# A change to a kernel

A Trainium2 kernel in Tile for eight cores. Each change is traced through the code before it is run; then its result is given, and at the end why.

## The inputs

From the reference program:

~~~python
D_MODEL = 1024
BATCH = 1
SEQ = 512
DEPTH = 2
GRID_W = 64
CTX_LEN = 256
N_MIXERS = 2
N_MLA = (DEPTH + 1) // 2
N_HYENA = DEPTH // 2
MLA_HEADS = 16
QK_NOPE = 64
QK_ROPE = 32
QK_DIM = QK_NOPE + QK_ROPE
V_HEAD = 64
Q_LORA = 512
KV_LORA = 256
ROPE_THETA = 10000.0
Q_BLOCK = 128
HY_BANDS = 16
HY_POS_DIM = 1 + 2 * HY_BANDS
HY_FILTER_HIDDEN = 64
HY_DECAY_SLOW = math.log(100.0) / 1.5
HY_DECAY_FAST = math.log(100.0) / 0.3
HY_FILTER_INIT = 0.02
D_FF = 2816
EPS = 1e-6
F32 = jnp.float32
kernel_name = 'hybrid_mla_hyena_prefix_dit'
~~~

The reference program's inputs, by name, type and shape, before any split over the cores:

~~~text
x: bfloat16 [1, 512, 1024]
c: bfloat16 [1, 1024]
ctx: bfloat16 [1, 256, 1024]
c_ctx: bfloat16 [1024]
mod_w: bfloat16 [2, 1024, 6144]
mod_b: bfloat16 [2, 6144]
norm_mix_g: bfloat16 [2, 1024]
norm_ffn_g: bfloat16 [2, 1024]
mla_w_dq: bfloat16 [1, 1024, 512]
mla_g_q: bfloat16 [1, 512]
mla_w_uq: bfloat16 [1, 512, 1536]
mla_w_dkv: bfloat16 [1, 1024, 288]
mla_g_kv: bfloat16 [1, 256]
mla_w_uk: bfloat16 [1, 256, 1024]
mla_w_uv: bfloat16 [1, 256, 1024]
mla_w_o: bfloat16 [1, 1024, 1024]
hy_w_in: bfloat16 [1, 1024, 3072]
hy_b_in: bfloat16 [1, 3072]
hy_conv_w: bfloat16 [1, 3, 3072]
hy_conv_b: bfloat16 [1, 3072]
hy_f_w1: bfloat16 [1, 33, 64]
hy_f_b1: bfloat16 [1, 64]
hy_f_freq1: bfloat16 [1, 64]
hy_f_w2: bfloat16 [1, 64, 64]
hy_f_b2: bfloat16 [1, 64]
hy_f_freq2: bfloat16 [1, 64]
hy_f_w3: bfloat16 [1, 64, 2048]
hy_decay: bfloat16 [1, 1024]
hy_d_bias: bfloat16 [1, 1024]
hy_w_out: bfloat16 [1, 1024, 1024]
hy_b_out: bfloat16 [1, 1024]
ffn_w_up: bfloat16 [2, 1024, 5632]
ffn_conv_w: bfloat16 [2, 3, 5632]
ffn_conv_b: bfloat16 [2, 5632]
ffn_w_down: bfloat16 [2, 2816, 1024]
final_g: bfloat16 [1024]
~~~

## The kernel

This version passes the check below. Parts that the changes do not touch are left out, as marked.

~~~python
import math
import ml_dtypes
import numpy as np
import concourse.bass as bass
from concourse import mybir
BF = mybir.dt.bfloat16
HF = mybir.dt.float16
F32 = mybir.dt.float32
I32 = mybir.dt.int32
ACT = mybir.ActivationFunctionType
ALU = mybir.AluOpType
AX = mybir.AxisListType
GROUP = [list(range(8))]
RANKS = ("core_a", "core_b", "hbm")
L = 512
FF = 352
EPS = 1e-6
SCALE = 1.0 / math.sqrt(96.0)
def input_shard_spec():
    return {
        "x": (None, RANKS, None),
        "ctx": (None, RANKS, None),
        "c": (None, RANKS),
        "c_ctx": (RANKS,),
        "mod_w": (None, RANKS, None),
        "mla_w_uq": (None, None, RANKS),
        "mla_w_uk": (None, None, RANKS),
        "mla_w_uv": (None, None, RANKS),
        "ffn_w_down": (None, RANKS, None),
        "hy_d_bias": (None, RANKS),
        "hy_decay": (None, RANKS),
    }
def _bf(a):
    return np.ascontiguousarray(np.asarray(a, dtype=np.float32).astype(ml_dtypes.bfloat16))
def _f32(a):
    return np.ascontiguousarray(np.asarray(a, dtype=np.float32))
def _rope_table(copies, scale=1.0):
    rows = L // 64
    row = np.repeat(np.arange(rows, dtype=np.float32), 64)
    col = np.tile(np.arange(64, dtype=np.float32), rows)
    half = 16
    inv = (10000.0 ** (-np.arange(0, half, 2, dtype=np.float32) / half)).astype(np.float32)
    ar, ac = row[:, None] * inv, col[:, None] * inv
    ang = np.concatenate([ar, ar, ac, ac], axis=-1)
    sign = np.where(np.arange(32) % 16 < 8, -1.0, 1.0)[:, None]
    cs = [np.cos(ang).T * scale] * copies + [np.sin(ang).T * sign * scale] * copies
    return _f32(np.concatenate(cs, axis=0))
def _pos_features():
    t = np.linspace(0.0, 1.0, L, dtype=np.float32)
    w = (2.0 * math.pi * np.arange(L, dtype=np.float32) / L).astype(np.float32)
    f = np.linspace(1e-4, 15, 16, dtype=np.float32)
    z = np.concatenate([t[:, None], np.cos(w[:, None] * f), -np.sin(w[:, None] * f)], axis=-1)
    return t, _f32(z.T)
def kernel(tc, ins, outs):
    nc = tc.nc
    pid = nc.partition_id()
    V, S, T, G, D = nc.vector, nc.scalar, nc.tensor, nc.gpsimd, nc.sync
    out = outs[0]
    n = np.arange(L, dtype=np.float64)
    ang = 2.0 * np.pi / 1024.0 * np.outer(n, n + 0.5)
    cs_lk = nc.inline_tensor(_bf(np.stack([np.cos(ang), np.sin(ang)])), name="cs_lk")
    cs_kl = nc.inline_tensor(_bf(np.stack([np.cos(ang).T, np.sin(ang).T]) / 32.0), name="cs_kl")
    rope_d = nc.inline_tensor(_rope_table(1), name="rope_d")
    ropeq_d = nc.inline_tensor(_rope_table(2, SCALE), name="ropeq_d")
    tvec, zfeat = _pos_features()
    zhi = _bf(zfeat)
    zf_d = nc.inline_tensor(np.concatenate([zhi, _bf(zfeat - zhi.astype(np.float32))], axis=0), name="zf_d")
    tv_d = nc.inline_tensor(_f32(-tvec.reshape(4, 128).T), name="tv_d")
    id_d = nc.inline_tensor(_bf(np.eye(128)), name="id_d")
    import contextlib
    with contextlib.ExitStack() as st:
        wp = st.enter_context(tc.sbuf_pool(name="wp", bufs=1))
        wk = st.enter_context(tc.sbuf_pool(name="wk", bufs=1))
        ps1 = tc.psum_pool(name="ps1", bufs=1)
        cur = {"p": ps1.__enter__(), "b": 3}
        ET = mybir.EngineType
        st.enter_context(tc.manual_schedule(engines={ET.PE, ET.Activation, ET.DVE, ET.Pool}))
        def sb(shape, dt, name, tag=None, bufs=None, pool=None):
            return (pool or wk).tile(list(shape), dt, name=name, tag=tag or name, bufs=bufs)
        def pt(shape, name, dt=F32, tag="b", bufs=None):
            bufs = bufs or cur["b"]
            return cur["p"].tile(list(shape), dt, name=name, tag=tag, bufs=bufs)
        def gate(load, after):
            tc.add_manual_dep(load.ins, after.ins.name,
                              mybir.DependencyInfo(mybir.DependencyClass.Sync, mybir.DependencyReason.DATA),
                              reason="load phase")
        cT = sb([128, 2], BF, "cT", pool=wp)
        modw = ins["mod_w"]
        mwa = sb([128, 2048], BF, "mwa", pool=wp)
        ident = sb([128, 128], BF, "ident", pool=wp)
        xc = sb([96, 1024], BF, "xc", pool=wp)
        D.dma_start(out=cT[:, 0:1], in_=ins["c"][0].rearrange("(p k) -> p k", k=1))
        S.dma_start(out=xc[0:64, :], in_=ins["x"][0])
        D.dma_start(out=cT[:, 1:2], in_=ins["c_ctx"][:].rearrange("(p k) -> p k", k=1))
        G.dma_start(out=ident[:], in_=id_d[:])
        D.dma_start(out=mwa[:, 0:1024], in_=modw[0, :, 0:1024])
        S.dma_start(out=xc[64:96, :], in_=ins["ctx"][0])
        D.dma_start(out=mwa[:, 1024:2048], in_=modw[0, :, 1024:2048])
        epst = sb([128, 1], F32, "epst")
        V.memset(epst[:], EPS)
        warm = sb([1, 2], F32, "warm")
        S.preload_act_table_set("natural_log_exp_and_others")
        rows2 = sb([118, 128], BF, "rows2", pool=wp)
        G.dma_start(out=rows2[0:96, :], in_=ins["mod_b"][:, :].rearrange("d (m p) -> (d m) p", p=128))
        G.dma_start(out=rows2[96:112, :], in_=ins["norm_mix_g"][:, :].rearrange("d (m p) -> (d m) p", p=128))
        G.dma_start(out=rows2[112:116, :], in_=ins["mla_g_q"][0].rearrange("(m p) -> m p", p=128))
        G.dma_start(out=rows2[116:118, :], in_=ins["mla_g_kv"][0].rearrange("(m p) -> m p", p=128))
        identh = sb([128, 128], HF, "identh", pool=wp)
        rows4 = sb([32, 128], BF, "rows4", pool=wp)
        wdkv = sb([128, 8, 288], BF, "wdkv", pool=wp)
        wdq = sb([128, 8, 512], BF, "wdq", pool=wp)
        rope = sb([128, L], F32, "rope", pool=wp)
        ropek = sb([128, 64], F32, "ropek", pool=wp)
        wuk = sb([128, 2, 128], BF, "wuk", pool=wp)
        wuv = sb([128, 2, 128], BF, "wuv", pool=wp)
        wuq = sb([128, 4, 192], BF, "wuq", pool=wp)
        mwb = sb([128, 4096], BF, "mwb", pool=wp)
        def loads_dkv(after, k):
            ld = D.dma_start(out=wdkv[:, k:k + 4, :], in_=ins["mla_w_dkv"][0].rearrange("(k p) n -> p k n", p=128)[:, k:k + 4, :])
            if after is not None:
                gate(ld, after)
        def loads_latent(after):
            def ld(o, i, q=D):
                gate(q.dma_start(out=o, in_=i), after)
            ld(wdq[:, 0:4, :], ins["mla_w_dq"][0].rearrange("(k p) n -> p k n", p=128)[:, 0:4, :])
            ld(wdq[:, 4:8, :], ins["mla_w_dq"][0].rearrange("(k p) n -> p k n", p=128)[:, 4:8, :])
            ld(ropek[64:128, :], rope_d[:, bass.ds(pid * 64, 64)])
            ld(wuk[:], ins["mla_w_uk"][0].rearrange("(k p) n -> p k n", p=128))
            ld(wuq[:], ins["mla_w_uq"][0].rearrange("(k p) n -> p k n", p=128))
            ld(wuv[:], ins["mla_w_uv"][0].rearrange("(k p) n -> p k n", p=128))
        def loads_q(after):
            gate(D.dma_start(out=rope[:], in_=ropeq_d[:]), after)
        def loads_mwb(after, hh):
                gate(D.dma_start(out=mwb[:, 2048 * hh:2048 * hh + 2048], in_=modw[0, :, 2048 + 2048 * hh:4096 + 2048 * hh]), after)
        wo = sb([128, 8, 1024], BF, "wo", pool=wp)
        rows1 = sb([64, 128], BF, "rows1", pool=wp)
        V.memset(rows1[:], 0.0)
        wup = [sb([128, 8, 2 * FF], BF, f"wup{l}", pool=wp) for l in range(2)]
        wdn = [sb([128, 3, 1024], BF, f"wdn{l}", pool=wp) for l in range(2)]
        tv = sb([128, 4], F32, "tv", pool=wp)
        decb = sb([128, 128], BF, "decb", pool=wp)
        win = sb([128, 8, 3, 128], BF, "win", pool=wp)
        wout = sb([128, 8, 1024], BF, "wout", pool=wp)
        fw1b = sb([66, 64], BF, "fw1b", pool=wp)
        fcol = sb([64, 4], BF, "fcol", pool=wp)
        zf = sb([66, L], BF, "zf", pool=wp)
        fw2b = sb([64, 64], BF, "fw2b", pool=wp)
        fw3b = sb([64, 2, 128], BF, "fw3b", pool=wp)
        def load_ffn(l, after, hh):
                src = ins["ffn_w_up"][l].rearrange("(k p) n -> p k n", p=128)
                for ag in range(2):
                    gate(D.dma_start(out=wup[l][:, 4 * hh:4 * hh + 4, FF * ag:FF * ag + FF],
                                     in_=src[:, 4 * hh:4 * hh + 4, bass.ds(pid * FF + 2816 * ag, FF)]), after)
        def load_down(l, after):
            gate(D.dma_start(out=wdn[l][:, 0:2, :], in_=ins["ffn_w_down"][l, 0:256].rearrange("(k p) n -> p k n", p=128)), after)
            gate(D.dma_start(out=wdn[l][0:96, 2, :], in_=ins["ffn_w_down"][l, 256:352]), after)
        def loads_attention(after):
            def ld(o, i):
                gate(D.dma_start(out=o, in_=i), after)
            big, small = [], []
            late["small"] = small
            for hh in range(4):
                big.append((wo[:, 2 * hh:2 * hh + 2, :],
                            ins["mla_w_o"][0].rearrange("(k p) n -> p k n", p=128)[:, 2 * hh:2 * hh + 2, :]))
            cw, cb = ins["ffn_conv_w"], ins["ffn_conv_b"]
            for ag in range(2):
                base = pid * FF + ag * 2816
                small.append((rows1[12 * ag:12 * ag + 12, :], cw.rearrange("l t n -> (l t) n")[:, bass.ds(base, 256)].rearrange("t (j p) -> t j p", p=128)))
                small.append((rows1[24 + 6 * ag:30 + 6 * ag, 0:96], cw[:, :, bass.ds(base + 256, 96)]))
                small.append((rows1[36 + 4 * ag:40 + 4 * ag, :], cb[:, bass.ds(base, 256)].rearrange("l (j p) -> l j p", p=128)))
                small.append((rows1[44 + 2 * ag:46 + 2 * ag, 0:96], cb[:, bass.ds(base + 256, 96)]))
            small.append((rows1[48:57, :], ins["hy_conv_w"][0].rearrange("t (g c) -> t g c", g=3)[:, :, bass.ds(pid * 128, 128)]))
            small.append((rows1[57:60, :], ins["hy_b_in"][0].rearrange("(g c) -> g c", g=3)[:, bass.ds(pid * 128, 128)]))
            small.append((rows1[60:63, :], ins["hy_conv_b"][0].rearrange("(g c) -> g c", g=3)[:, bass.ds(pid * 128, 128)]))
            small.append((rows1[63:64, :], ins["hy_d_bias"][:, :]))
            small.extend(pool_loads[11:])
            for i, b in enumerate(big):
                ld(*b)
                for c in small[2 * i:2 * i + 2]:
                    ld(*c)
        def loads_pool():
            small = []
            small.append((rows4[0:16, :], ins["norm_ffn_g"][:, :].rearrange("d (m p) -> (d m) p", p=128)))
            small.append((rows4[16:24, :], ins["final_g"][:].rearrange("(m p) -> m p", p=128)))
            small.append((rows4[24:32, :], ins["hy_b_out"][0].rearrange("(m p) -> m p", p=128)))
            for o, i in ((fcol[:, 0:1], "hy_f_b1"), (fcol[:, 1:2], "hy_f_freq1"), (fcol[:, 2:3], "hy_f_b2"), (fcol[:, 3:4], "hy_f_freq2")):
                small.append((o, ins[i][0].rearrange("(p k) -> p k", k=1)))
            small.append((decb[:], ins["hy_decay"][0:1, :].to_broadcast([128, 128])))
            small.append((tv[:], tv_d[:]))
            small.append((zf[:], zf_d[:]))
            small.append((fw1b[0:33, :], ins["hy_f_w1"][0]))
            small.append((fw1b[33:66, :], ins["hy_f_w1"][0]))
            small.append((fw2b[:], ins["hy_f_w2"][0]))
            small.append((fw3b[:], ins["hy_f_w3"][0].rearrange("h (a n) -> h a n", a=2)[:, :, bass.ds(pid * 128, 128)]))
            return small
        def loads_mod1(after):
            mw1 = sb([128, 6144], BF, "mw1", pool=wp, tag="mwb")
            for hh in range(4):
                gate(D.dma_start(out=mw1[:, 1536 * hh:1536 * hh + 1536], in_=modw[1, :, 1536 * hh:1536 * hh + 1536]), after)
            late.update(mw1=mw1)
            small = late["small"]
            for i in range(3):
                load_up0(i, after)
                for o, i_ in (small[8 + 2 * i:10 + 2 * i] if i < 2 else small[12:]):
                    gate(D.dma_start(out=o, in_=i_), after)
        def load_up0(i, after):
            src = ins["ffn_w_up"][0].rearrange("(k p) n -> p k n", p=128)
            hh, ag = i // 2, i % 2
            gate(D.dma_start(out=wup[0][:, 4 * hh:4 * hh + 4, FF * ag:FF * ag + FF],
                             in_=src[:, 4 * hh:4 * hh + 4, bass.ds(pid * FF + 2816 * ag, FF)]), after)
        def loads_tlk(after):
            def ld(o, i):
                gate(D.dma_start(out=o, in_=i), after)
            tlk = [sb([128, 4, L], BF, f"tlk{i}", pool=wp, tag=("mwa", "wdkv")[i]) for i in range(2)]
            for i in range(2):
                ld(tlk[i][:], cs_lk[i].rearrange("(k p) n -> p k n", p=128))
            late.update(tlk=tlk)
        late = {}
        def loads_hyena_in(after):
            def ld(o, i):
                gate(D.dma_start(out=o, in_=i), after)
            ld(wdn[0][:, 0:2, :], ins["ffn_w_down"][0, 0:256].rearrange("(k p) n -> p k n", p=128))
            ld(wdn[0][0:96, 2, :], ins["ffn_w_down"][0, 256:352])
            loads_tlk(after)
            for g in range(3):
                ld(win[:, :, g, :], ins["hy_w_in"][0].rearrange("(k p) n -> p k n", p=128)[:, :, bass.ds(pid * 128 + 1024 * g, 128)])
            load_wout(1, after)
        def loads_tkl(i, after):
            def ld(o, i):
                gate(D.dma_start(out=o, in_=i), after)
            if "tkl" not in late:
                late["tkl"] = sb([128, 2, 4, L], BF, "tkl", pool=wp, tag="wdq")
            ld(late["tkl"][:, i], cs_kl[i].rearrange("(k p) n -> p k n", p=128))
        def load_wout(hh, after):
            gate(D.dma_start(out=wout[:, 2 * hh:2 * hh + 2, :],
                             in_=ins["hy_w_out"][0].rearrange("(k p) n -> p k n", p=128)[:, 2 * hh:2 * hh + 2, :]), after)
        def copy_(eng, o, i):
            return eng.copy(o, i) if eng is S else eng.tensor_copy(o, i)
        ones = sb([128, 128], BF, "ones", pool=wp)
        V.memset(ones[:], 1.0)
        onesm = sb([128, 128], BF, "onesm", pool=wp)
        V.memset(onesm[:], 1.0 / 1024.0)
        def preload(func, ap):
            if func is ACT.Ln:
                S.preload_act_table_set("natural_log_exp_and_others")
            else:
                S.activation(warm[:, 0:1], ap, func, scale=0.0, bias=1.0)
        def rsqrt(ms_ps, n_, w, name):
            x = sb([128, w], F32, name + "x", tag="rsx", bufs=2)
            S.activation(x[0:n_, :], ms_ps, ACT.Ln, bias=epst[0:n_, :])
            y = sb([128, w], F32, name + "y", tag="rsy", bufs=2)
            S.activation(y[0:n_, :], x[0:n_, :], ACT.Exp, scale=-0.5)
            return y
        def bc_tok(v, k, t):
            return v.unsqueeze(1).to_broadcast([128, k, t])
        def bc_feat(v, k, t):
            return v.unsqueeze(2).to_broadcast([128, k, t])
        def transpose_rows(rows, nrows, name, eng, **pk):
            p = pt([128, nrows], name + "p", BF, **(pk or dict(tag="m", bufs=1)))
            T.transpose(p[:], rows[:], ident[0:nrows, 0:nrows])
            o = sb([128, nrows], F32, name)
            copy_(eng, o[:], p[:])
            return o
        def heat(n_, b=False):
            if cur["b"] == 3 and not b:
                p = pt([128, 2, 512], "heat", tag="w", bufs=2)[:, 0, :]
            else:
                p = pt([128, 512], "heat")[:]
            for _ in range(n_):
                T.matmul(p.rearrange("p (a b) -> p a b", a=4), lhsT=ones[:], rhs=ones[:].unsqueeze(1).to_broadcast([128, 4, 128]),
                         start=True, stop=True)
        def open_cc(outs_, n_):
            ctx = tc.collective(replica_groups=GROUP, shared_outs=outs_, sems=n_)
            return ctx, ctx.__enter__()
        def send(cc, i, dst, src, **pat):
            inc = cc.remote_dma_broadcast_einops(dst, src, remote_sem=cc.sems[i], **pat)
            cc.wait_inc(cc.sems[i], inc, acquire=[dst])
        kT = [sb([128, 768], HF, f"kT{h}") for h in range(2)]
        va = sb([128, 6, 2, 65], HF, "va")
# ... lines 280 to 305 left out
        for k in range(8):
            T.transpose(xtp[:, k, :], xc[:, 128 * k:128 * k + 128], ident[0:96, 0:96])
        sq = sb([128, 8, 96], BF, "sq")
        S.activation(sq[:], xtp[:], ACT.Square, scale=1.0 / 32.0)
# ... lines 310 to 312 left out
            def mm(i):
                for m in range(n_ * i, n_ * i + n_):
                    T.matmul(p[:, m, :], lhsT=w[:, 128 * m:128 * m + 128], rhs=sc[:, 0:nc_], start=True, stop=True)
            def done():
                o = sb([128, ntile * nc_], F32, name)
                cp = V.tensor_copy(o[:], p[:].rearrange("p m c -> p (m c)"))
                return o, cp
# ... lines 320 to 323 left out
        def mod_sum(g, n_, name):
            o = sb([128, n_], F32, name)
            V.tensor_reduce(o[:], g[:].rearrange("p r n -> p n r"), axis=AX.X, op=ALU.add)
            return o
        ma, cp = modmm(mwa, 16, 2, "ma")
        loads_latent(cp)
        send(cc1, 0, mga8[:], ma[:], repeat="R p c -> S p R c")
        ssp = pt([128, 96], "ssp")
        for k in range(8):
# ... lines 333 to 360 left out
        def rot_cols(dst, src):
            d = dst.rearrange("p k (a b c) -> p k a b c", a=2, b=2)
            s = src.rearrange("p k (a b c) -> p k a b c", a=2, b=2)
            for b in range(2):
                G.tensor_copy(d[:, :, :, b, :], s[:, :, :, 1 - b, :])
# ... lines 366 to 388 left out
        for m in range(2):
            lk = V.scalar_tensor_tensor(pkv[:, m, :], kvp[m][:], gkv[:, m:m + 1], rkv[:], ALU.mult, ALU.mult)
        send(cc1, 1, kvall[:], pkv[:], repeat="R p m t -> S p m (R t)")
        cqp = pt([128, 4, 64], "cqp", tag="w", bufs=2)
        for m in range(4):
# ... lines 394 to 404 left out
        for m in range(4):
            lq = V.scalar_tensor_tensor(pq[:, m, :], cqp[:, m, :], gq[:, m:m + 1], rq[:], ALU.mult, ALU.mult)
        send(cc1, 2, qall[:], pq[:], repeat="R p m t -> S p R m t")
        pool_loads = loads_pool()
        loads_q(lq)
# ... lines 410 to 423 left out
        for m in range(2):
            T.matmul(knp[:, 0, :], lhsT=wuk[:, m, :], rhs=kvall[:, m, 0:512], start=m == 0, stop=m == 1)
        for m in range(2):
            T.matmul(knp[:, 1, 0:256], lhsT=wuk[:, m, :], rhs=kvall[:, m, 512:768], start=m == 0, stop=m == 1)
        kn = knp[:].rearrange("p a b -> p (a b)")
        for h in range(2):
            V.tensor_copy(kT[h][64:96, :], kvall[64:96, 2, :])
        for h in range(2):
            copy_(S if h == 0 else V, kT[h][0:64, :], kn[64 * h:64 * h + 64, 0:768])
        vp = pt([128, 2, 512], "vp", tag="w", bufs=2)
        vpf = vp[:].rearrange("p a b -> p (a b)")
# ... lines 435 to 448 left out
        for h in range(2):
            S.mul(qT[h][0:64, :], qn[64 * h:64 * h + 64, :], SCALE)
            V.tensor_tensor(qT[h][64:96, :], t1[32 * h:32 * h + 32, :], t2[32 * h:32 * h + 32, :], ALU.add)
        nm = sb([128, 2, 4], HF, "nm")
        oq = sb([128, 4, 128], HF, "oq", tag="t1", bufs=5)
        mrow, pT, opp = {}, {}, {}
        def score(h, qt):
            sp = pt([128, 2, 512], f"sp{h}{qt}", tag="w", bufs=2)
            lq = qT[h][:, 128 * qt:128 * qt + 128]
            T.matmul(sp[:, 0, :], lhsT=lq, rhs=kT[h][:, 0:512], start=True, stop=True)
            T.matmul(sp[:, 1, 0:256], lhsT=lq, rhs=kT[h][:, 512:768], start=True, stop=True)
            V.tensor_reduce(nm[:, h, qt:qt + 1], sp[:].rearrange("p a b -> p (a b)")[:, 0:768], axis=AX.X,
                            op=ALU.max, negate=True)
        def maxrow(h, qt):
            if qt == 0:
                mrow[h] = pt([1, L], f"mrow{h}", tag="m", bufs=1)
            T.matmul(mrow[h][:, 128 * qt:128 * qt + 128], lhsT=nm[:, h, qt:qt + 1], rhs=identh[:], start=True, stop=True)
            if qt == 3:
                copy_(V if h else S, qT[h][96:97, :], mrow[h][:])
        def probs(h, j):
            if j == 0:
                pT[h] = sb([128, 6, L], HF, f"pT{h}", tag="pT", bufs=2)
            stp = pt([128, L], f"st{h}{j}")
            T.matmul(stp[:], lhsT=kT[h][:, 128 * j:128 * j + 128], rhs=qT[h][:], start=True, stop=True)
            S.activation(pT[h][:, j, :], stp[:], ACT.Exp)
        def values(h):
            op = pt([128, 4, 65], f"op{h}", tag="m", bufs=1)
            for qt in range(4):
                for j in range(6):
                    T.matmul(op[:, qt, :], lhsT=pT[h][:, j, 128 * qt:128 * qt + 128], rhs=va[:, j, h, :], start=j == 0, stop=j == 5)
            rc = sb([128, 4], F32, f"rc{h}")
            V.reciprocal(rc[:], op[:, :, 64])
            V.tensor_tensor(oq[:, :, 64 * h:64 * h + 64], op[:, :, 0:64], bc_feat(rc[:], 4, 64), ALU.mult)
        def make_A(mod, base, g, name):
            A = sb([128, 8], F32, name)
            V.scalar_tensor_tensor(A[:], mod[:, base:base + 8], 1.0, g, ALU.add, ALU.mult)
            return A
        def shift_vec(mod, base, name):
            o = sb([128, 8], HF, name)
            V.tensor_copy(o[:], mod[:, base:base + 8])
            return o
# ... lines 490 to 492 left out
            def mm(j):
                c0, c1_ = mts[j]
                for ag in range(2):
                    for k in range(8):
                        T.matmul(bwp[0:c1_ - c0, ag, j:j + 1], lhsT=wup[l][:, k, FF * ag + c0:FF * ag + c1_], rhs=Bv[:, k:k + 1],
                                 start=k == 0, stop=k == 7)
            parts = ((128, 0, 2), (96, 2, 3))
            nbw, bb = sb([128, 2, 3], F32, f"nbw{l}"), sb([128, 2, 3], F32, f"bb{l}")
            def grab():
                for n, j0, j1 in parts:
                    V.tensor_scalar(nbw[0:n, :, j0:j1], bwp[0:n, :, j0:j1], -1.0, None, ALU.mult)
            def finish():
                for (n, j0, j1), bias in zip(parts, (biasA[:, :, l, :], biasB[0:96, :, l:l + 1])):
                    V.tensor_tensor(bb[0:n, :, j0:j1], nbw[0:n, :, j0:j1], s3[0:n, l, :, j0:j1], ALU.mult)
                    V.tensor_tensor(bb[0:n, :, j0:j1], bias, bb[0:n, :, j0:j1], ALU.subtract)
                return nbw, bb
            return mm, grab, finish
        MAGIC = 1.5 * 2.0 ** 23
        side = {}
        def sin_pe(i, lhsT, rhs, early=False):
            p = pt([64, L], f"f{i}p", **(dict(tag="w", bufs=2) if early else {}))
            T.matmul(p[:], lhsT=lhsT, rhs=rhs, start=True, stop=True)
            return p
        def sin_a(i, p, E, early=False):
            t = sb([64, L], F32, f"ft{i}", tag="hT")
            if early:
                V.tensor_scalar(t[:], p[:], fs[:, i, 0:1], fs[:, i, 1:2], ALU.mult, ALU.add)
            else:
                S.activation(t[:], p[:], ACT.Identity, scale=fs[:, i, 0:1], bias=fs[:, i, 1:2])
            side["t"] = t
            def reduce_():
                r = sb([64, L], F32, f"fr{i}", tag="sq")
                E.tensor_scalar(r[:], t[:], MAGIC, MAGIC, ALU.add, ALU.subtract)
                E.tensor_tensor(t[:], t[:], r[:], ALU.subtract)
            return reduce_
        def sin_b(i):
            o = sb([64, L], HF, f"fo{i}", tag="t1", bufs=5)
            S.activation(o[:], side["t"][:], ACT.Sin, scale=2.0 * math.pi * (1.0 - 2.0 ** -22))
            side["h"] = o
# ... lines 532 to 536 left out
        mb0, cp = mb_done()
        send(cc1, 3, mgb8[:], mb0[:], repeat="R p c -> S p R c")
        loads_mod1(cp)
        score(1, 0)
# ... lines 541 to 587 left out
        load_up0(3, V.tensor_copy(oT[:], otp[:]))
        send(cc1, 4, oall[:], oT[:], rearrange="R p (S t) -> S p R t")
        v1, v4 = sb([128, 64], F32, "v1"), sb([128, 32], F32, "v4")
        V.tensor_copy(v1[:], v1p[:])
# ... lines 592 to 602 left out
        def residual_norm(produce, xin, gate_, A, cc, s0, halls, rall, name, hooks={}):
# ... lines 604 to 606 left out
            def stat(c):
                for mm in range(2):
                    T.matmul(sp[:], lhsT=onesm[:], rhs=sqs[c][:, mm, :], start=c == 0 and mm == 0, stop=c == 3 and mm == 1)
            for c in range(4):
# ... lines 611 to 616 left out
                for mm in range(2):
                    m = 2 * c + mm
                    V.scalar_tensor_tensor(xo[:, m, :], p[:, mm, :], gate_[:, m:m + 1], xin[:, m, :], ALU.mult, ALU.add)
                    S.mul(xa[:, mm, :], xo[:, m, :], A[:, m:m + 1])
                s2 = sb([128, 2, 64], BF, f"{name}q{c}", tag="nsq", bufs=2)
                V.tensor_tensor(s2[:], xo[:, 2 * c:2 * c + 2, :], xo[:, 2 * c:2 * c + 2, :], ALU.mult)
                sqs.append(s2)
                send(cc, s0 + c, halls[c][:], xa[:], repeat="R p m t -> S p R m t")
            if "pe" in hooks:
                hooks["pe"]()
            stat(3)
            r = rsqrt(sp[:], 128, 64, name + "r")
            send(cc, s0 + 4, rall[:], r[:, 0:64], repeat="R p t -> S p R t")
            return xo
        def out_proj(src, w, name):
            def produce(c):
                p = pt([128, 2, 64], f"{name}p{c}")
                for mm in range(2):
                    m = 2 * c + mm
                    for k in range(8):
                        T.matmul(p[:, mm, :], lhsT=w[:, k, 128 * m:128 * m + 128], rhs=src[:, k, :], start=k == 0, stop=k == 7)
                return p
            return produce
        def conv_pad(zr, n, nbw):
            G.tensor_copy(zr[0:n, 0:L + 2:L + 1], nbw.to_broadcast([n, 2]))
        def conv_zr(p, n, rall, zr):
            V.tensor_tensor(zr[0:n, 1:L + 1], p[0:n, :], rall[0:n].rearrange("p r t -> p (r t)"), ALU.mult)
        def conv_act(zr, n, w, b, name, y0_act):
            y = sb([128, L], HF, name, tag="th", bufs=4)
            if y0_act:
                S.activation(y[0:n, :], zr[0:n, 1:L + 1], ACT.Identity, bias=b, scale=w[1])
            t = sb([128, L], HF, name + "t", tag="taptmp", bufs=3)
            S.mul(t[0:n, :], zr[0:n, 0:L], w[0])
            return y, t
        def conv_taps(zr, y, t, n, w, b, y0_act, name):
            if not y0_act:
                V.tensor_scalar(y[0:n, :], zr[0:n, 1:L + 1], w[1], b, ALU.mult, ALU.add)
            t2 = sb([128, L], HF, name, tag="t2h", bufs=2)
            V.tensor_scalar(t2[0:n, :], zr[0:n, 2:L + 2], w[2], None, ALU.mult)
            V.tensor_tensor(y[0:n, :], y[0:n, :], t2[0:n, :], ALU.add)
            V.tensor_tensor(y[0:n, :], y[0:n, :], t[0:n, :], ALU.add)
# ... lines 658 to 661 left out
            def up(i, k0, k1):
                j, ag = tiles[i]
                c0, c1_ = mts[j]
                if i not in ps:
                    ps[i] = pt([128, L], f"up{l}{i}")
                for k in range(k0, k1):
                    mm = T.matmul(ps[i][0:n[i], :], lhsT=wup[l][:, k, FF * ag + c0:FF * ag + c1_],
                                  rhs=halls[k // 2][:, :, k % 2, :], start=k == 0, stop=k == 7)
                return mm
            return up, ps
        def ffn(l, ups, rall, bias, hooks, next_cc):
# ... lines 673 to 677 left out
            for i, (j, ag) in enumerate(tiles):
                w[i] = [v1[0:n[i], c:c + 1] for c in ([12 * ag + 6 * l + 2 * t + j for t in range(3)] if j < 2
                                                       else [24 + 6 * ag + 3 * l + t for t in range(3)])]
            def pad_(i):
                j, ag = tiles[i]
                zr[i] = sb([128, L + 2], HF, f"zr{l}{i}", tag="zr", bufs=4)
                conv_pad(zr[i], n[i], nbw[0:n[i], ag, j:j + 1])
            def bias_(i):
                j, ag = tiles[i]
                return bb[0:n[i], ag, j:j + 1]
            def zr_(i):
                conv_zr(ps[i], n[i], rall, zr[i])
                y[i], z[i] = conv_act(zr[i], n[i], w[i], bias_(i), f"y{l}{i}", i < 5)
            def taps(i):
                conv_taps(zr[i], y[i], z[i], n[i], w[i], bias_(i), i < 5, f"yt{l}{i}")
                z[i] = y[i]
            def silu_(i):
                s_ = sb([128, L], HF, f"sg{l}{i}", tag="sg", bufs=2)
                S.activation(s_[0:n[i], :], z[i][0:n[i], :], ACT.Silu)
                z[i] = s_
            def mult_(j):
                nn = n[2 * j]
                V.tensor_tensor(act[0:nn, j, :], z[2 * j][0:nn, :], z[2 * j + 1][0:nn, :], ALU.mult)
            def hook(i):
                if i in hooks:
                    hooks[i]()
# ... lines 704 to 717 left out
            for i in (2, 3, 4, 5):
                up(i, 0, 8)
                hook(("pe", i))
                if i == 4:
                    conv_zr(ps[4], n[4], rall, zr[4])
                else:
                    if i == 5:
                        cv = pt([128, L], f"cv{l}")
# ... lines 726 to 736 left out
                elif i % 2:
                    silu_(i - 1)
                else:
                    mult_(i // 2 - 1)
                    if i == 2:
# ... lines 742 to 749 left out
            def down(m, jj):
                if m not in dn:
                    dn[m] = pt([128, L], f"dn{l}{m}")
                for j in jj:
                    nn = mts[j][1] - mts[j][0]
                    mm = T.matmul(dn[m][:], lhsT=wdn[l][0:nn, j, 128 * m:128 * m + 128], rhs=act[0:nn, j, :], start=j == 0, stop=j == 2)
                return mm
            first = 4 if "filters" in hooks else 6
            for m in range(first):
                mm = down(m, (0, 1))
# ... lines 760 to 763 left out
            for c in range(4):
                for mm in range(2):
                    m = 2 * c + mm
                    down(m, (2,) if m < first else (0, 1, 2))
                    src = dn[m][:].rearrange("p (s t) -> p s t", s=8)
                    if m < 7:
                        copy_(V if mm else S, rsb[:, c, :, mm, :], src)
                    else:
                        V.tensor_copy(rsb[:, c, 0:4, mm, :], src[:, 0:4])
                        S.copy(rsb[:, c, 4:8, mm, :], src[:, 4:8])
                send(cc3, c, rcv[:, c], rsb[:, c], rearrange="R p S m t -> S p R m t")
                hook(("sent", c))
            def produce(c):
                sm = pt([128, 2, 64], f"sm{l}{c}")
                for R in range(8):
                    T.matmul(sm[:], lhsT=identh[:], rhs=rcv[:, c, R], start=R == 0, stop=R == 7)
                return sm
            return produce, c3, cc3, extra
        mod1 = sb([128, 48], F32, "mod1")
        fpq = sb([128, 2, 4, 128], BF, "fpq", tag="wq", pool=wp)
        H = sb([128, 3, 4, 128], HF, "H")
        dgf = sb([96, 2, 3, 96], HF, "dgf")
        dgh = sb([128, 2, 3, 128], HF, "dgh")
        dgd = sb([128, 128], HF, "dgd")
        def dg_builds():
            G.tensor_scalar(dgd[:], identh[:], v1[:, 63:64], None, ALU.mult)
            for t in range(3):
                for l in range(2):
                    G.tensor_scalar(dgf[:, l, t, :], identh[0:96, 0:96], v1[0:96, 30 + 3 * l + t:31 + 3 * l + t], None, ALU.mult)
                for g in range(2):
                    G.tensor_scalar(dgh[:, g, t, :], identh[:], v1[:, 48 + 3 * t + g:49 + 3 * t + g], None, ALU.mult)
        def ffn0_start():
            dg_builds()
            preload(ACT.Silu, epst[0:1, :])
            V.tensor_tensor(mod1[:], mod_sum(mg18, 48, "mg1s")[:], v2[:, 48:96], ALU.add)
            side["A3"] = make_A(mod1, 8, gmix[1], "A3")
            side["A4"] = make_A(mod1, 32, gffn[1], "A4")
            side["B3"] = shift_vec(mod1, 0, "B3")
            side["B4"] = shift_vec(mod1, 24, "B4")
        def filters_pe():
            f0r = pt([1, 128], "f0r")
            T.matmul(f0r[:], lhsT=side["h"][:, 0:1], rhs=fw3b[:, 0, :], start=True, stop=True)
            side["f0r"] = f0r
            for a in range(2):
                f3p = pt([128, 4, 128], f"f3p{a}")
                for lt in range(4):
                    T.matmul(f3p[:, lt, :], lhsT=side["h"][:, 128 * lt:128 * lt + 128], rhs=fwq[:, a, :], start=True, stop=True)
                side[f"f3p{a}"] = f3p
        def filters_dve(a):
            V.tensor_tensor(fpq[:, a], side[f"f3p{a}"][:], fwin[:], ALU.mult)
            V.tensor_tensor(fpq[0:1, a, 0, :], side["f0r"][:], fwin[0:1, 0, :], ALU.mult)
            if a:
                V.tensor_scalar(fpq[0:1, 1, 0, :], fpq[0:1, 0, 0, :], -1.0, None, ALU.mult)
        def filter_dft(a):
            hp = pt([128, 4, 128], f"hp{a}")
            for kt in range(4):
                for lt in range(4):
                    T.matmul(hp[:, kt, :], lhsT=late["tlk"][a][:, lt, 128 * kt:128 * kt + 128], rhs=fpq[:, a, lt, :],
                             start=lt == 0, stop=lt == 3)
            side[f"hp{a}"] = hp
        def hyena_bias_pe():
            bwp = pt([128, 3], "bwh")
            side["bwh"] = bwp
            for g in range(3):
                for k in range(8):
                    T.matmul(bwp[:, g:g + 1], lhsT=win[:, k, g, :], rhs=side["B3"][:, k:k + 1], start=k == 0, stop=k == 7)
        def hyena_bias():
            bwp = side["bwh"]
            nbw, bb = sb([128, 3], F32, "nbwh"), sb([128, 3], F32, "bbh")
            V.scalar_tensor_tensor(nbw[:], bwp[:], -1.0, v1[:, 57:60], ALU.mult, ALU.subtract)
            V.tensor_tensor(bb[:], nbw[:], s3h[:], ALU.mult)
            V.tensor_tensor(bb[:], v1[:, 60:63], bb[:], ALU.subtract)
            return nbw, bb
        def norm_bufs(name):
            hs = [sb([128, 8, 2, 64], HF, f"{name}h{c}", tag=("hallA", "hallA2", "hallB", "hallB2")[c]) for c in range(4)]
            return hs, sb([128, 8, 64], F32, name + "r", tag="rall")
        def next_cc0(rcv):
            hs, ra = norm_bufs("n2")
            ctx, cc = open_cc([rcv[:]] + [x[:] for x in hs] + [ra[:]], 9)
            return ctx, cc, (hs, ra)
        gffn = [v4[:, 8 * l:8 + 8 * l] for l in range(2)]
        gfin = v4[:, 16:24]
        bout = v4[:, 24:32]
        load_wout(0, cp1)
        send(cc1, 10, mg18[:], mb1[:], repeat="R p c -> S p R c")
        c1.__exit__(None, None, None)
        bw_mm0, bw_grab0, bw_fin0 = ffn_bias(0, B2)
        up0 = ffn_up(0, halls)
        x1 = residual_norm(out_proj(oall, wo, "x1"), xT[:, :, 0:64], mod0[:, 16:24], A2, cc1, 5, halls, rall, "x1",
                           {1: lambda: bw_mm0(0), 2: lambda: bw_mm0(1), 3: lambda: bw_mm0(2), "pe": lambda: (up0[0](0, 0, 2), up0[0](1, 0, 2))})
        bw_grab0()
        tapA = v1[:, 0:24].rearrange("p (a l t j) -> p a l t j", a=2, l=2, t=3)
        tapB = v1[:, 24:36].rearrange("p (a l t) -> p a l t", a=2, l=2)
        biasA = v1[:, 36:44].rearrange("p (a l j) -> p a l j", a=2, l=2)
        biasB = v1[:, 44:48].rearrange("p (a l) -> p a l", a=2)
        s3 = sb([128, 2, 2, 3], F32, "s3")
        V.memset(s3[:], 0.0)
        for l in range(2):
            for o, tap in ((s3[:, l, :, 0:2], lambda t: tapA[:, :, l, t, :]), (s3[0:96, l, :, 2:3], lambda t: tapB[0:96, :, l, t:t + 1])):
                V.tensor_tensor(o, tap(0), tap(1), ALU.add)
                V.tensor_tensor(o, o, tap(2), ALU.add)
        s3h = sb([128, 3], F32, "s3h")
        hyw = v1[:, 48:57].rearrange("p (t g) -> p t g", g=3)
        V.tensor_tensor(s3h[:], hyw[:, 0, :], hyw[:, 1, :], ALU.add)
        V.tensor_tensor(s3h[:], s3h[:], hyw[:, 2, :], ALU.add)
        bias0 = bw_fin0()
        sin_red()
        produce, c3, cc3, (halls, rall) = ffn(0, up0, rall, bias0, {
            "start": ffn0_start, "loads": loads_hyena_in, ("act", 0): lambda: sin_b(0),
            ("pe", 3): lambda: sin_a(1, sin_pe(1, fw2b[:], side["h"][:]), G)(), "sin": lambda: sin_b(1), "down": lambda mm: loads_tkl(0, mm), "filters": filters_pe, ("sent", 1): lambda: filters_dve(0), }, next_cc0)
        hz = {}
        def hin(g, k0, k1):
            if g not in hz:
                hz[g] = pt([128, L], f"hz{g}")
            for k in range(k0, k1):
                mm = T.matmul(hz[g][:], lhsT=win[:, k, g, :], rhs=halls[k // 2][:, :, k % 2, :], start=k == 0, stop=k == 7)
            return mm
        x2 = residual_norm(produce, x1, mod0[:, 40:48], side["A3"], cc3, 4, halls, rall, "x2",
                           {1: lambda: filter_dft(0), 3: hyena_bias_pe, "pe": lambda: (hin(2, 0, 2), hin(1, 0, 2))})
        filters_dve(1)
        bwh = hyena_bias()
        c3.__exit__(None, None, None)
        nbw, bb = bwh
        hw = {}
        for g in range(3):
            hw[g] = [v1[:, 48 + 3 * t + g:49 + 3 * t + g] for t in range(3)]
        hzr = [sb([128, L + 2], HF, f"hzr{g}", tag="zr", bufs=4) for g in range(3)]
        for g in (2, 1, 0):
            conv_pad(hzr[g], 128, nbw[:, g:g + 1])
        m1 = hin(2, 2, 4)
        hin(2, 4, 8)
        S.copy(H[:, 0], side["hp0"][:])
        S.copy(H[:, 2], H[:, 0])
        conv_zr(hz[2], 128, rall, hzr[2])
        z2, t2_ = conv_act(hzr[2], 128, hw[2], bb[:, 2:3], "hy2", True)
        hin(1, 2, 8)
        filter_dft(1)
        S.copy(H[:, 1], side["hp1"][:])
        t22 = sb([128, L], HF, "hyt2", tag="t2h", bufs=2)
        V.tensor_scalar(t22[:], hzr[2][:, 2:L + 2], hw[2][2], None, ALU.mult)
        conv_zr(hz[1], 128, rall, hzr[1])
        V.tensor_tensor(z2[:], z2[:], t22[:], ALU.add)
        V.tensor_tensor(z2[:], z2[:], t2_[:], ALU.add)
        def hconv(g):
            cv = pt([128, L], f"hcv{g}")
            for t in range(3):
                T.matmul(cv[:], lhsT=dgh[:, g, t, :], rhs=hzr[g][:, t:t + L], start=t == 0, stop=t == 2)
            return cv
        cv1 = hconv(1)
        vv = sb([128, L], HF, "vv", tag="t1", bufs=5)
        V.scalar_tensor_tensor(vv[:], cv1[:], bb[:, 1:2], z2[:], ALU.add, ALU.mult)
        hin(0, 0, 4)
        vtp = pt([128, L], "vtp", HF)
        for lt in range(4):
            T.transpose(vtp[:, 128 * lt:128 * lt + 128], vv[:, 128 * lt:128 * lt + 128], identh[:])
        vT = sb([128, 4, 128], HF, "vT", tag="t1", bufs=5)
        S.copy(vT[:], vtp[:].rearrange("p (a b) -> p a b", a=4))
        m2 = hin(0, 4, 8)
        loads_tkl(1, m1)
        load_wout(2, m1)
        load_wout(3, m1)
        load_ffn(1, m1, 0)
        conv_zr(hz[0], 128, rall, hzr[0])
        yall = sb([128, 8, 64], HF, "yall", tag="oall")
        halls3, rall3 = norm_bufs("n3")
        c4, cc4 = open_cc([yall[:]] + [x[:] for x in halls3] + [rall3[:]], 6)
        gb = sb([128, 8], F32, "gbout")
        gbi = G.tensor_tensor(gb[:], mod1[:, 16:24], bout, ALU.mult)
        load_ffn(1, gbi, 1)
        xb = sb([128, 8, 64], F32, "xb", tag="xT")
        G.tensor_tensor(xb[:], x2[:], bc_feat(gb[:], 8, 64), ALU.add)
        yp = pt([128, L], "yp")
        Y = sb([128, 2, 4, 128], HF, "Y", tag="wkpe", pool=wp)
        for half in range(2):
            Vs = []
            k0 = 2 * half
            for a in range(2):
                Vp = pt([128, 2, 128], f"Vp{half}{a}")
                for kt in range(2):
                    for lt in range(4):
                        T.matmul(Vp[:, kt, :], lhsT=late["tlk"][a][:, lt, 128 * (k0 + kt):128 * (k0 + kt) + 128], rhs=vT[:, lt, :],
                                 start=lt == 0, stop=lt == 3)
                vs = sb([128, 2, 128], HF, f"Vs{half}{a}", tag="Vs", bufs=4)
                S.mul(vs[:], Vp[:], 1.0 / 16.0)
                Vs.append(vs)
            P = [sb([128, 2, 2, 128], HF, f"pr{half}{i}", tag="pr", bufs=2) for i in range(2)]
            for a in range(2):
                V.tensor_tensor(P[a][:], Vs[a][:].unsqueeze(1).to_broadcast([128, 2, 2, 128]), H[:, a:a + 2, k0:k0 + 2, :], ALU.mult)
            V.tensor_tensor(Y[:, 0, k0:k0 + 2, :], P[0][:, 0], P[1][:, 0], ALU.add)
            V.tensor_tensor(Y[:, 1, k0:k0 + 2, :], P[1][:, 1], P[0][:, 1], ALU.subtract)
        cv0 = hconv(0)
        T.matmul(yp[:], lhsT=dgd[:], rhs=vv[:], start=True, stop=False)
        z0 = sb([128, L], HF, "hy0", tag="th", bufs=4)
        S.activation(z0[:], cv0[:], ACT.Identity, bias=bb[:, 0:1])
        for half in range(2):
            for a in range(2):
                for kt in range(2 * half, 2 * half + 2):
                    T.matmul(yp[:], lhsT=Y[:, a, kt, :], rhs=late["tkl"][:, a, kt, :], start=False,
                             stop=half == 1 and a == 1 and kt == 3)
        yo = sb([128, L], HF, "yo", tag="t1", bufs=5)
        V.tensor_tensor(yo[:], yp[:], z0[:], ALU.mult)
        send(cc4, 0, yall[:], yo[:], rearrange="R p (S t) -> S p R t")
        preload(ACT.Ln, Y[0:1, 0, 0, 0:1])
        bw_mm, bw_grab, bw_fin = ffn_bias(1, side["B4"])
        heat(7)
        up1 = ffn_up(1, halls3)
        x3 = residual_norm(out_proj(yall, wout, "x3"), xb, mod1[:, 16:24], side["A4"], cc4, 1, halls3, rall3, "x3",
                           {1: lambda: bw_mm(0), 2: lambda: bw_mm(1), 3: lambda: bw_mm(2), "pe": lambda: (up1[0](0, 0, 2), up1[0](1, 0, 2))})
        bw_grab()
        bias1 = bw_fin()
        c4.__exit__(None, None, None)
        fallt = sb([64, 2, 8, 512], BF, "fallt", tag="wo", pool=wp)
        def next_cc1(rcv):
            ctx, cc = open_cc([rcv[:], fallt[:]], 6)
            return ctx, cc, None
        produce, c5, cc5, _ = ffn(1, up1, rall3, bias1, {"start": lambda: preload(ACT.Silu, epst[0:1, :]), "loads": lambda mm: load_down(1, mm)}, next_cc1)
        gate2 = mod1[:, 40:48]
        x4 = sb([128, 8, 64], F32, "x4", tag="xres", bufs=2)
        stp = pt([64, 1], "fst", tag="m", bufs=1)
        fp = [pt([64, 512], f"fp{i}", HF) for i in range(2)]
        sqs, xgs = [], []
        def fin_pe(c):
            for mm in range(2):
                m = 2 * c + mm
                T.transpose(fp[m // 4][:, 128 * (m % 4):128 * (m % 4) + 128], xgs[c][:, mm, :], identh[:])
                T.matmul(stp[:], lhsT=sqs[c][:, mm, :], rhs=onesm[:, 0:1], start=m == 0, stop=m == 7)
        for c in range(4):
            p = produce(c)
            if c:
                fin_pe(c - 1)
            xg = sb([128, 2, 64], HF, f"xg{c}", tag="xa", bufs=4)
            for mm in range(2):
                m = 2 * c + mm
                V.scalar_tensor_tensor(x4[:, m, :], p[:, mm, :], gate2[:, m:m + 1], x3[:, m, :], ALU.mult, ALU.add)
                S.mul(xg[:, mm, :], x4[:, m, :], gfin[:, m:m + 1])
            s2 = sb([128, 2, 64], BF, f"fq{c}", tag="nsq", bufs=2)
            V.tensor_tensor(s2[:], x4[:, 2 * c:2 * c + 2, :], x4[:, 2 * c:2 * c + 2, :], ALU.mult)
            sqs.append(s2)
            xgs.append(xg)
        fin_pe(3)
        rf = rsqrt(stp[:], 64, 1, "rf")
        fo = [sb([64, 512], BF, f"fo{i}", tag=("xc", "wuk")[i], pool=wp) for i in range(2)]
        ov = out[0].rearrange("(r t) (h f) -> h t r f", r=8, h=2)
        S.mul(fo[0][:], fp[0][:], rf[0:64, 0:1])
        V.tensor_scalar(fo[1][:], fp[1][:], rf[0:64, 0:1], None, ALU.mult)
        for i in range(2):
            send(cc5, 4 + i, fallt[:, i], fo[i][:], repeat="R p f -> S p R f")
        c5.__exit__(None, None, None)
        D.dma_start(out=ov[0], in_=fallt[:, 0])
        S.dma_start(out=ov[1], in_=fallt[:, 1])
~~~

## The check

Each version is built for the chip and then run in the instruction-level simulator with its race detector on. The run must end, and the outputs must be finite and agree with the reference within bounds. A version can fail by a data race, a semaphore race, a deadlock, NaN or inf, wrong values, a read of memory that it has not written, or a refusal by the build. The simulator fills memory that was never written with NaN and refuses most reads of bytes that still belong to an earlier tile. Tile gives a tile its slot at its first write; tiles of one tag take their slots in the order in which the code first writes them, while other ready work may be reordered; a deadlock over slots is found when the kernel is built.

## Change 1, to the kernel above

~~~diff
--- before.py
+++ after.py
@@ -3,6 +3,8 @@
 import numpy as np
 import concourse.bass as bass
 from concourse import mybir
+from concourse.libnrt import PhysicalAddress
+from concourse.replica_groups import get_dma_mask_from_physical, logical_to_physical_core_id
 BF = mybir.dt.bfloat16
 HF = mybir.dt.float16
 F32 = mybir.dt.float32
@@ -972,8 +974,9 @@
         bw_grab()
         bias1 = bw_fin()
         c4.__exit__(None, None, None)
-        fallt = sb([64, 2, 8, 512], BF, "fallt", tag="wo", pool=wp)
+        fallt = sb([64, 8, 1024], BF, "fallt", tag="wo", pool=wp)
         def next_cc1(rcv):
+            G.memset(fallt[:], 0.0)
             ctx, cc = open_cc([rcv[:], fallt[:]], 6)
             return ctx, cc, None
         produce, c5, cc5, _ = ffn(1, up1, rall3, bias1, {"start": lambda: preload(ACT.Silu, epst[0:1, :]), "loads": lambda mm: load_down(1, mm)}, next_cc1)
@@ -1002,12 +1005,20 @@
             xgs.append(xg)
         fin_pe(3)
         rf = rsqrt(stp[:], 64, 1, "rf")
-        fo = [sb([64, 512], BF, f"fo{i}", tag=("xc", "wuk")[i], pool=wp) for i in range(2)]
-        ov = out[0].rearrange("(r t) (h f) -> h t r f", r=8, h=2)
-        S.mul(fo[0][:], fp[0][:], rf[0:64, 0:1])
-        V.tensor_scalar(fo[1][:], fp[1][:], rf[0:64, 0:1], None, ALU.mult)
-        for i in range(2):
-            send(cc5, 4 + i, fallt[:, i], fo[i][:], repeat="R p f -> S p R f")
+        fo = sb([64, 1024], BF, "fo", tag="xc", pool=wp)
+        S.mul(fo[:, 0:512], fp[0][:], rf[0:64, 0:1])
+        V.tensor_scalar(fo[:, 512:1024], fp[1][:], rf[0:64, 0:1], None, ALU.mult)
+        for arm in tc.SwitchCoreId([ET.Pool], n=128):
+            me = arm.logical % 8
+            phys = [logical_to_physical_core_id(arm.logical - me + r) for r in range(8)]
+            masks = [get_dma_mask_from_physical(phys[r], phys[0]) if r else 0 for r in range(8)]
+            if me:
+                to = PhysicalAddress.from_phys(phys[0])
+                cc5.remote_dma(fallt[:, me, :], fo[:], remote_sem=cc5.sems[4], pid=to.pnc, routing_id=to.rid, dma_engine_mask=masks[me])
+            else:
+                cc5.wait_inc(cc5.sems[4], sum(m.bit_count() for m in masks), acquire=[fallt[:]])
         c5.__exit__(None, None, None)
-        D.dma_start(out=ov[0], in_=fallt[:, 0])
-        S.dma_start(out=ov[1], in_=fallt[:, 1])
+        ov = out[0].rearrange("(r t) f -> t r f", r=8)
+        S.dma_start(out=ov[:, 0], in_=fo[:])
+        D.dma_start(out=ov[:, 1:5], in_=fallt[:, 1:5])
+        S.dma_start(out=ov[:, 5:8], in_=fallt[:, 5:8])
~~~

### Trace

1. The diff, in order.
   - Imports: `PhysicalAddress`, `get_dma_mask_from_physical`, `logical_to_physical_core_id`.
   - `fallt` goes from [64, 2, 8, 512] to [64, 8, 1024] BF, tag "wo".
   - `G.memset(fallt[:], 0.0)` is added in `next_cc1`, before `open_cc`.
   - `fo` becomes one [64, 1024] tile, tag "xc"; tag "wuk" loses a user.
   - Two broadcasts on sems 4 and 5 become a `SwitchCoreId` on Pool. Seven cores issue `remote_dma` to core 0; core 0 waits on `cc5.sems[4]`.
   - Output: three DMAs, rank block 0 from `fo`, blocks 1 to 7 from `fallt`.

2. Shapes and slots. `fallt` is 8*1024*2 = 16384 bytes per partition, the same as before (2*8*512*2) and the same as `wo` (8*1024*2). `fo` is 2048 bytes; the "xc" slot was [96, 1024] BF, also 2048 bytes. SBUF does not grow.

3. Does the memset reach the "wo" slot while `wo` is still read? `wo` is read by `out_proj(oall, wo, "x1")`, in the first residual norm. The memset is traced inside `ffn(1, ...)`, after x1, x2 and x3. It is the first write of `fallt`, so Tile makes it wait for the release of `wo`, which depends on every accessor. The slot hand-over holds. The tile has 64 partitions and lies in SBUF, legal for Pool.

4. Can a remote row land on core 0 before its memset, and be zeroed? The memset stands before `open_cc([rcv[:], fallt[:]], 6)`, with `fallt` a shared output. A core's readiness for `fallt` is therefore traced after its own write of that tile. A sender's `cc5.remote_dma` belongs to the same collective. In addition, a sender's `fo` depends on `x4`, which sums `rcv` through `produce(c)`, and `rcv` holds a part from core 0 sent on cc5. Where `ffn` calls `next_cc` is left out, but the callback's own lines fix memset before open. The value path supports the same order, provided that core 0's sends follow its open, as their use of `cc3` requires.

5. Who writes `fo` before its reads? `S.mul(fo[:, 0:512], fp[0][:], ...)` and `V.tensor_scalar(fo[:, 512:1024], fp[1][:], ...)` cover all 1024 columns on 64 partitions. Both read fp16 PSUM tiles, unchanged, and write SBUF. Pool's remote DMA and the ScalarE-queue output DMA both read `fo[:]`, so Tile tracks both writers. The two later accesses are reads, which cannot conflict. The older "xc" tile was last read by the early transposes.

6. The switch by hand.
   - Logical 0: me = 0, phys = physical of 0 to 7, masks[0] = 0. It waits for the sum of bit counts of masks[1..7].
   - Logical 1: me = 1, target `phys[0]`, destination `fallt[:, 1, :]` ([64, 1024]) from `fo[:]` ([64, 1024]), mask masks[1].
   - Logical 4: `arm.logical - me + r` gives 0 to 7 again, destination row 4, masks[4].
   - Logical 7: row 7, masks[7].
   - Arms 8 to 127 repeat this in their own group of eight and are not taken by an eight-core run.
   Sender and receiver compute each mask from the same pair, so the count matches if each selected engine posts one increment.

7. Can the semaphore wait pass early? Seven DMAs share `sems[4]`. The Trainium skill's DMA page warns that two transfers sharing one semaphore can meet a partial threshold. Here the threshold is the total over all seven: it is met only when every engine of every sender has posted. No later increment on `sems[4]` exists that could fill in for a missing one. The warned case needs a threshold below the total.

8. Sem 5 and the unwaited cores. `open_cc(..., 6)` still makes six semaphores; the four partial-sum sends use 0 to 3 and the gather uses 4. Sem 5 has no increment and no wait. On cores 1 to 7, `sems[4]` receives nothing and nothing waits, so no hang arises there. Core 0's wait depends on seven sends, none of which waits for core 0's wait. There is no cycle.

9. Output reads on core 0. `ov` is "t r f" with r = 8. `ov[:, 0]` is [64, 1024] from `fo`; `ov[:, 1:5]` and `ov[:, 5:8]` take `fallt` rows 1 to 4 and 5 to 7. Rows 0 to 7 are covered once, with disjoint DRAM writes. The wait acquires `fallt[:]`, so the two later DMAs depend on it through the switch. `fallt[:, 0]` is written by the memset and never read. The order of features is 0:512 from `fp[0]`, 512:1024 from `fp[1]`, as the earlier h = 2 split gave.

10. Output on cores 1 to 7. No remote row reaches their `fallt`; the DMAs read the zeros of the memset. So rank block 0 of their `out` holds their own rows and the rest holds 0. This is finite and fully written, so neither NaN nor an unwritten read follows. Does the check compare those copies? The printed check says only that the outputs agree with the reference. `input_shard_spec` shards inputs and no printed line says from which core the output is taken. If every copy is compared, the values fail plainly. The zero fill and the asymmetric arms fit an output taken from the group's first core. The printed lines do not settle it.

11. Neighbours and removed waits. The two broadcasts carried `wait_inc` on sems 4 and 5 on every core; both go, and core 0's single wait replaces them. On other cores nothing remote writes `fallt`, so no wait is owed. The Pool memset's neighbours in `ffn` are partly left out; it shares no bytes with the pad copies.

12. Weighing. Slots, shapes, counts and order close. The riskiest new access is the remote write into `fallt[:, me, :]`, closed by the memset before `open_cc` and by the full-sum wait with `acquire=[fallt[:]]`. The open exposure is step 10: the seven partial outputs, fatal if compared. The forecast leans narrowly to a pass, with wrong values as the main alternative.

Verdict before the run: it passes the check (chance of passing: 56 in 100).

### Result

The version passed the check.

## Why change 1 passed

A near version read memory that it had not written, or went out of bounds:

~~~text
concourse.bass_interp.WorkerFailure: Worker process crashed during simulation: 2 (exit code 1), 3 (exit code 1), 4 (exit code 1), 5 (exit code 1), 6 (exit code 1), 7 (exit code 1), 8 (exit code 1)
Worker 2 raised RuntimeError: Attempt to read data for sbuf tensor fallt_1752 (id: 225) accessed memory that's potentially conflicting with
- wo_142 (line 81, id: 23)
(The other workers' errors are in this exception's `raised`, and on stderr.)
~~~

From that version to this one:

~~~diff
--- before.py
+++ after.py
@@ -977,4 +977,5 @@
         fallt = sb([64, 8, 1024], BF, "fallt", tag="wo", pool=wp)
         def next_cc1(rcv):
+            G.memset(fallt[:], 0.0)
             ctx, cc = open_cc([rcv[:], fallt[:]], 6)
             return ctx, cc, None
~~~

The easiest place to break is `D.dma_start(out=ov[:, 1:5], in_=fallt[:, 1:5])` and its partner for `fallt[:, 5:8]`. They stand after the switch, so every core runs them, but rows arrive only on the core of arm `me == 0`. On the other seven nothing remote writes `fallt`, and its "wo" slot last held the weight tile `wo`.

`G.memset(fallt[:], 0.0)` keeps this right. It writes all 64 partitions, 16384 bytes in each, is the tile's first write, and so takes the slot over from `wo`; the seven cores then copy out zeros.

The near version lacks only that line. Its message names `fallt_1752` read over `wo_142` in worker 2 and lists workers 2 to 8 as crashed: seven workers, all but the first, likely the seven cores without arrivals. The deciding rule, from the check, is that most reads of bytes still belonging to an earlier tile are refused, as this one was.

In the kernel before the change, the two `repeat=` broadcasts filled `fallt` on every core, so its output reads needed no memset.

Core 0's rows are held by the tools' rule: `acquire=[fallt[:]]` makes the reads after the join wait for the announced total. The memset precedes `open_cc`, so no arriving row should be zeroed.

On a chip. No chip run of this version is shown, and a pass in the simulator leaves that open.

The trace in hindsight. Step 10 decided it: the other cores' DMAs "read the zeros of the memset", so no unwritten read follows. Step 12 ranked the remote write as riskiest; the near run failed at a local read of `fallt`, printed for worker 2, and seven workers crashed.

Step 6, "It waits for the sum of bit counts", is false: here `wait_inc` only declares the count and executes nothing; the later reads of `fallt` wait. Step 8, "On cores 1 to 7, `sems[4]` receives nothing and nothing waits", is false: their reads stand after the join and wait for the largest count announced over the arms, and the join pads these cores' counts up to it. Step 11, "no wait is owed", falls for the same reason.

Steps 3 and 4 rested on `ffn` calling `next_cc`, which is left out. The pass settles step 10's doubt: the partial outputs did not fail this check.

To carry over. When an all-core broadcast becomes a gather to one core, check the reads after the switch on the cores that receive nothing: a local write of all the bytes that they read, such as the memset here, keeps those reads from being refused.
